# A change to a kernel

A Trainium2 kernel in raw Bass. Each change is traced through the code before it is run; then its result is given, and at the end why.

## The inputs

From the reference program:

~~~python
D_MODEL = 2048
BATCH = 1
SEQ = 512
DEPTH = 1
CHUNK = 64
D_MIX = D_MODEL
N_ATTN_HEADS = 16
HEAD_DIM = 64
D_ATTN = N_ATTN_HEADS * HEAD_DIM
D_RNN = D_MIX - D_ATTN
N_RNN_BLOCKS = 16
RNN_BLOCK = D_RNN // N_RNN_BLOCKS
RNN_CONV_W = 4
RG_C = 8.0
D_FF = 3 * D_MODEL
FFN_CONV_W = 3
Q_BLOCK = 128
EPS = 1e-6
D_IN = 3 * D_ATTN + N_ATTN_HEADS + 2 * D_RNN
SPLITS = (D_ATTN, 2 * D_ATTN, 3 * D_ATTN, 3 * D_ATTN + N_ATTN_HEADS, 3 * D_ATTN + N_ATTN_HEADS + D_RNN)
kernel_name = "fox_rglru_hymba_sandwich_block"
_drawn_inputs = setup_inputs
def setup_inputs(seed: int = 0) -> dict:
    key = jax.random.key(seed)
    ks = jax.random.split(key, 24)
    f32 = jnp.float32
    nrm = lambda k, shape, s: jax.random.normal(k, shape, f32) * s
    gain = lambda k, shape: 1.0 + 0.02 * jax.random.normal(k, shape, f32)
    L = DEPTH
    u = jax.random.uniform(ks[10], (L, D_RNN), f32, 0.9, 0.999)
    a0 = u ** (1.0 / RG_C)
    rg_lambda = jnp.log(a0) - jnp.log1p(-a0)
    return {
        "x": jax.random.normal(ks[0], (BATCH, SEQ, D_MODEL), f32),
        "norm_mix_pre": gain(ks[1], (L, D_MODEL)),
        "w_in": nrm(ks[2], (L, D_MODEL, D_IN), D_MODEL ** -0.5),
        "b_forget": 2.0 + 0.5 * jax.random.normal(ks[3], (L, N_ATTN_HEADS), f32),
        "conv_rnn_w": nrm(ks[4], (L, RNN_CONV_W, D_RNN), RNN_CONV_W ** -0.5),
        "conv_rnn_b": nrm(ks[5], (L, D_RNN), 0.01),
        "w_rg_a": nrm(ks[6], (L, N_RNN_BLOCKS, RNN_BLOCK, RNN_BLOCK), RNN_BLOCK ** -0.5),
        "b_rg_a": nrm(ks[7], (L, D_RNN), 0.01),
        "w_rg_x": nrm(ks[8], (L, N_RNN_BLOCKS, RNN_BLOCK, RNN_BLOCK), RNN_BLOCK ** -0.5),
        "b_rg_x": nrm(ks[9], (L, D_RNN), 0.01),
        "rg_lambda": rg_lambda,
        "norm_attn_out": gain(ks[11], (L, D_ATTN)),
        "norm_rnn_out": gain(ks[12], (L, D_RNN)),
        "w_out": nrm(ks[13], (L, D_MIX, D_MODEL), D_MIX ** -0.5),
        "norm_mix_post": gain(ks[14], (L, D_MODEL)),
        "norm_ffn_pre": gain(ks[15], (L, D_MODEL)),
        "w_gate": nrm(ks[16], (L, D_MODEL, D_FF), D_MODEL ** -0.5),
        "w_up": nrm(ks[17], (L, D_MODEL, D_FF), D_MODEL ** -0.5),
        "conv_ffn_w": nrm(ks[18], (L, FFN_CONV_W, D_FF), FFN_CONV_W ** -0.5),
        "conv_ffn_b": nrm(ks[19], (L, D_FF), 0.01),
        "w_down": nrm(ks[20], (L, D_FF, D_MODEL), D_FF ** -0.5),
        "norm_ffn_post": gain(ks[21], (L, D_MODEL)),
    }
def setup_inputs(seed=0):
    import zlib
    import numpy as np
    out = dict(_drawn_inputs(seed))
    spreads = {}
    factors = {'b_rg_a': 26.838,
     'b_rg_x': 8.0,
     'norm_attn_out': 16.333,
     'norm_rnn_out': 17.232,
     'norm_mix_post': 3.389,
     'norm_ffn_pre': 3.309,
     'conv_ffn_b': 22.862,
     'norm_ffn_post': 16.402}
    for name, (base, spread) in spreads.items():
        noise = np.random.default_rng([zlib.crc32(name.encode()), seed]).standard_normal(out[name].shape)
        drawn = base * np.exp(spread * noise) if base else spread * noise
        out[name] = __import__('jax').numpy.asarray(drawn.astype(out[name].dtype))
    for name, factor in factors.items():
        out[name] = (out[name] * factor).astype(out[name].dtype)
    return out
~~~

## The kernel

This version passes the check below. Parts that the changes do not touch are left out, as marked.

~~~python
from contextlib import ExitStack
import concourse.bass as bass
from concourse import mybir
F32 = mybir.dt.float32
F32R = mybir.dt.float32r
ALU = mybir.AluOpType
ACT = mybir.ActivationFunctionType
AXX = mybir.AxisListType.X
P = 128
S = 512
D = 2048
KT = D // P
DA = 1024
NP = DA // P
HD = 64
RG_C = 8.0
FF = 3 * D
FT = FF // P
QT = S // P
UK = 8
UW = UK * P
EPS = 1e-6
SCALE = HD ** -0.5
NEG = -1e30
PER_PAIR = 10
U_MIX = 2
# ... lines 27 to 33 stand in the diff
HS = S // 2
GROUPS = 4
PER_GROUP = FT // 2
NU = U_DOWN + GROUPS * PER_GROUP
N_OUT, N_FF, N_FAST, N_HID = U_OUT - U_MIX, U_FF - U_MIX, U_FAST - U_MIX, U_HID - U_MIX
CH = 3
CK = UK
PAIRS_OUT = KT // 2
ND = CH * PAIRS_OUT
NF = NS + ND
HT = FT // 2
T_PLACE = {0: 0, 2: 1, 4: 2, 5: 3, 3: 4, 1: 5, 6: 6}
ADD_BY_DVE = (15,)
ADD_BY_PE = (1, 3, 5, 8, 10, 13)
ADD_BY_POOL = (0, 2, 4, 6, 7, 9, 11, 12, 14)
UNSPLIT = {NS: (1, 2, 3, 4, 6), NS + 1: (6,), NS + PAIRS_OUT: (3, 4, 6), NS + 2 * PAIRS_OUT: (3, 4, 6)}
T_TURNS = (((0, -9), (5, 10), (1, 12), (2, 13), (3, 14), (4, 15), (6, 23)),
           ((0, 2), (1, 7), (2, 8), (5, 11), (3, 13), (4, 15), (6, 17)),
           ((0, 2), (1, 7), (2, 8), (5, 11), (3, 13), (4, 15), (6, 17)))
def split_here(i, n):
    return n not in UNSPLIT.get(i, ())
def splits(i, n):
    return N_FAST + 7 * i + n + 1 - sum(1 for j, left in UNSPLIT.items() for m in left if (j, m) <= (i, n))
# ... lines 57 to 88 left out
def at_least(eng, sem, value):
    if isinstance(value, int) and value <= 0:
        return
    eng.wait_ge(sem, value)
# ... lines 93 to 105 left out
def block_kernel(nc, xT, par_d, weights, gate_w, out):
# ... lines 107 to 110 left out
    with ExitStack() as ctx:
        def sb_in(stack, name, shape, dt=F32):
            return stack.enter_context(nc.sbuf_tensor(name, [P, *shape], dt))
        def sb(name, shape, dt=F32):
            return sb_in(ctx, name, shape, dt)
        def sem(name):
            return ctx.enter_context(nc.semaphore(name))
# ... lines 118 to 132 left out
        banks = [ctx.enter_context(nc.psum_tensor(f"bank{i}", [P, S], F32)) for i in range(8)]
        PJ, SB, PT = banks[0:2], banks[2:5], banks[5:8]
        HEAD_BANKS = (SB, PT)
        OUT_BANKS = ((SB[0], SB[1]), (SB[2], PJ[1]), (PJ[0], PT[0]), (PT[1], PT[2]))
# ... lines 137 to 201 left out
        tsum_f32 = sb_in(plain, "tsum_f32", [4, 2, UK, HS])
        plain.close()
        ffn = ExitStack()
        tsum = sb_in(ffn, "tsum", [4, 2, UK, HS], F32R)
# ... lines 206 to 214 left out
        gb = sb_in(ffn, "gb", [S + 2])
# ... lines 216 to 221 left out
        names = """par_landed hi_done split_done unit_used consts_set zeros_set
# ... lines 223 to 230 left out
            gate_taken tap_done conv_done gelu_done h_done x1_gained t_formed t_hi_done t_split
# ... lines 232 to 239 left out
        (par_landed, hi_done, split_done, unit_used, consts_set, zeros_set,
# ... lines 241 to 250 left out
         gate_taken, tap_done, conv_done, gelu_done, h_done, x1_gained, t_formed,
         t_hi_done, t_split,
# ... lines 253 to 290 left out
        def k_tiles(t):
            return t.rearrange("p (a b n) -> p a b n", b=2, n=P)
        def w_slot(q):
            k = (q + 2) % 3
            return (k_tiles(w_2[:, 0]), k_tiles(w_2[:, 1])) if k == 2 else (w_hi[k], w_lo[k])
        w3_hi, w3_lo = k_tiles(w_3[:, 0]), k_tiles(w_3[:, 1])
        def act_quadrant(r, n):
            c = slice(HS * n, HS * n + HS)
            return [a[:, UK * r:UK * r + UK, c] for a in (act_hi, act_lo, act_hi_f32, act_lo_f32)]
        def t_slot(t):
            return tsum[:, t, 0], tsum[:, t, 1], tsum_f32[:, t, 0], tsum_f32[:, t, 1]
        P00, P01, P10, P11 = [act_quadrant(r, n) for r in range(2) for n in range(2)]
        T0, T1, T2, T3 = [t_slot(t) for t in range(4)]
        OPERANDS = ((P00, T0, T1, T2, P10, P11, T3), (P01, P00, T0, T1, T2, P10, P11), (T3, P01, P00, T0, T1, T2, P10),
                    (P11, T3, P01, P00, T0, T1, P10))
        def operand(i, n):
            return OPERANDS[0 if i < NS else 1 + (i - NS) // PAIRS_OUT][n]
        def t_free_after(c, n):
            last = N_FAST + 7 * (NS - 1 + PAIRS_OUT * c)
            if n == 0:
                return last - 7 if c else N_FAST
            return last + 7 if c == CH - 1 and n == 6 else last + n
# ... lines 313 to 319 stand in the diff
        def in_two(t):
            return t.rearrange("p (a n) -> p a n", n=HS)
        def down_weights(i, r, kh):
            c, o = (i - NS) // PAIRS_OUT, (i - NS) % PAIRS_OUT
            u, n = U_DOWN + o // 2 * PER_GROUP + CK * c, o % 2 * 2 * P + r * P
            return weights[u:u + CK].rearrange("u p (t n) -> t p u n", t=2)[kh][:, :, n:n + P]
        def q_place(m):
            return (p1[:], pu[:]) if m < 2 else (sq[:, 0, 0:HS], sq[:, 0, HS:S])
        def in_k(t):
            return t.rearrange("p (u n) -> p u n", n=P)
        RAW_OF = (lambda i: raw[:, 0], lambda i: raw_s24[:], lambda i: raw_s1[:, i % 2], lambda i: raw_s3[:],
                  lambda i: raw[:, 1], lambda i: raw_s24[:], lambda i: raw_a22[:])
        block = ctx.enter_context(nc.Block())
        @block.sync
        def _(sp):
            sp.dma_start(par[:], par_d).then_inc(par_landed, 16)
            def x_in(c):
                k0, k1 = X_CHUNKS[c]
                sp.dma_start(x_sb[:, k0:k1], xT[:, k0:k1]).then_inc(x_landed[c], 16)
            def opening_unit(m):
                c = m * 2 * P
                if m > 1:
# ... lines 342 to 362 left out
            for h in range(2):
                sp.dma_start(f_raw[:, h * UK:h * UK + UK],
# ... lines 365 to 392 left out
            whole_units((N_FF + OPEN) // 2, N_FAST // 2)
            def weights_read(i, n):
                if split_here(i, n):
                    sp.wait_ge(split_done, splits(i, n))
                else:
                    sp.wait_ge(unit_used, N_FAST + 7 * i + n + 1)
                    if n == 2:
                        sp.wait_ge(s2_done, i + 1)
            for i in range(NF):
                u = U_FF + 4 * (PLAIN + i)
# ... lines 403 to 415 left out
                else:
                    sp.wait_ge(split_done, N_FAST - 1)
# ... lines 418 to 432 left out
                else:
                    sp.wait_ge(split_done, N_FAST)
# ... lines 435 to 446 left out
            for t in range(KT):
                sp.wait_ge(x1_stored, 16 * KT)
                sp.wait_ge(unit_used, N_FAST + 7 * (NF - 1) + 1 + t // 8)
# ... lines 450 to 460 left out
        def _(pool):
# ... lines 462 to 510 left out
            def store_pair(m):
                pool.wait_ge(h_done, 2 * m + 2)
# ... lines 513 to 550 left out
            def load_first_y():
                pool.wait_ge(h_done, FT)
# ... lines 553 to 557 left out
            def load_other_y():
                pool.wait_ge(unit_used, N_FAST + 7 * (NS + 2 * PAIRS_OUT - 1) + 6)
# ... lines 560 to 564 left out
            def add_to_s1(i):
                pool.wait_ge(s1_half[i % 2], i // 2 * 16 + 16)
                pool.dma_start(raw_s1[:, i % 2], weights[U_FF + 4 * (PLAIN + i) + 3], accum_op=ALU.add).then_inc(
                    s1_landed[i % 2], 16)
            def add_to_s3(i):
                pool.wait_ge(s3_half, 16 * i + 16)
                pool.dma_start(raw_s3[:], weights[U_FF + 4 * (PLAIN + i)], accum_op=ALU.add).then_inc(s3_landed, 16)
            for j in range(PLAIN - 2):
# ... lines 573 to 575 left out
            store_after(PLAIN - 2)
            add_to_s1(1)
            for i in range(NF):
# ... lines 579 to 587 left out
                if i >= NS - 1 and c < CH and o == 0:
                    for n in range(1, 3):
                        load_t(c, n)
                    if i == NS - 1:
                        store_after(PLAIN - 1 + i)
                    for n in range(3, 7):
                        load_t(c, n)
                elif i <= NS:
                    store_after(PLAIN - 1 + i)
# ... lines 597 to 609 left out
        def _(act):
            def split(u, s, more=MORE):
                act.wait_ge(raw_landed[s], (u - s) * 8 + (16 + more[s]))
                at_least(act, unit_used, u - 1)
                act.activation(w_hi[s], k_tiles(raw[:, s]), ACT.Copy).then_inc(hi_done, 1)
# ... lines 615 to 651 left out
            def v_his(p):
                act.wait_ge(vt_done, p)
                act.activation(v_hi, by_head(PJ[1]), ACT.Copy).then_inc(v_hi_done, 1)
# ... lines 655 to 664 left out
            def pair(p, first):
# ... lines 666 to 680 left out
                if first:
                    split(u + 5, 1, MORE_MIX)
                    high_of(q_hi, ev, q_taken, p, q_hi_done)
                    attention_low(p, PJ[0], PJ[1])
                    high_of(xc_hi, xc, xc_done, p, xc_hi_done)
                else:
# ... lines 687 to 689 left out
                    attention_low(p, PJ[0], PJ[1])
# ... lines 691 to 694 left out
                if first:
                    gates(p + 1, PT[0], PT[1])
                else:
                    gates(p + 1, PT[0], PT[1])
# ... lines 699 to 756 left out
            root(1, PT[2], std)
            act.wait_ge(f_done, 1)
            act.activation(w2[0:2 * NP], PJ[0][32:32 + 2 * NP], ACT.Copy).then_inc(f_low_done, 1)
# ... lines 760 to 765 left out
            gates(1, PT[0], PT[2])
# ... lines 767 to 769 left out
            for e, bank in enumerate((PT[0], PT[2])):
# ... lines 771 to 797 left out
            attention_low(NP, PJ[0], PT[0])
# ... lines 799 to 810 left out
            root(2, PT[1], rms_a[:], DA)
            root(3, PT[2], rms_b[:], DA)
# ... lines 813 to 846 left out
            def gelu_gate(j):
                act.wait_ge(conv_done, j + 1)
                act.activation(cv[:], cv[:], ACT.Gelu_apprx_tanh).then_inc(gelu_done, 1)
# ... lines 850 to 855 left out
            def gain_x1(k):
                act.wait_ge(act_split, AFTER_Y + k + KT // 2 + 1)
                for n in (k, k + KT // 2):
                    ins = act.activation(x1[:, n], x1[:, n], ACT.Copy, scale=col("g_ffn", n))
                ins.then_inc(x1_gained, 1)
            def t_hi(k):
                act.wait_ge(t_formed, k + 1)
                act.activation(tsum[:, :, 0, k], sq[:].rearrange("p a (b n) -> p (a b) n", n=HS), ACT.Copy).then_inc(
                    t_hi_done, 1)
            def last_tap(j):
                at_least(act, h_done, j)
                act.wait_ge(gate_taken, j + 1)
                act.activation(cv[:], gb[:, 2:2 + S], ACT.Identity, scale=col("ffn_w", j + 2 * FT),
                               bias=col("ffn_b", j)).then_inc(tap_done, 1)
            split(N_FF + 9, 1)
            act.wait_ge(x1_stored, 16 * KT)
            gain_x1(0)
            gain_x1(1)
            split(N_FF + 10, 0)
            gain_x1(2)
            gain_x1(3)
            split(N_FF + 11, 1)
            t_hi(0)
            split(N_FF + 12, 0)
# ... lines 880 to 915 stand in the diff
                    return
                if n == 0:
                    act.wait_ge(a11_landed, 16 * i + 16)
                elif n == 1:
                    act.wait_ge(s2_done, i + 1)
                elif n == 2:
                    wait_s1(act, i)
                elif n == 3:
                    wait_s3(act, i)
                elif n == 4:
                    act.wait_ge(a12_landed, 16 * i + 16)
                elif n == 5:
                    act.wait_ge(s4_done, i + 1)
                else:
                    act.wait_ge(a22_landed, 16 * i + 16)
                act.wait_ge(unit_used, N_FAST + q - 2)
                if q == 0:
                    act.wait_ge(t_formed, 8)
                act.activation(w_slot(q)[0], k_tiles(RAW_OF[n](i)), ACT.Copy).then_inc(hi_done, 1)
            def t_n_hi(c, n):
                act.wait_ge(t_landed[n], 16 * c + 16)
                hi, _, _, summed = operand(NS + PAIRS_OUT * c, n)
# ... lines 938 to 947 left out
            def y_square(k, done):
                act.wait_ge(done, NS + 2 * PAIRS_OUT + k // 2 + 1)
                at_least(act, yacc_added, k)
                act.activation(sq[:, 1], Y_TILES[k], ACT.Square).then_inc(ysq2_done, 1)
            hi(0, 0)
            last_tap(PLAIN - 1)
            hi(0, 1)
            for i in range(NF):
                j = PLAIN + i
# ... lines 957 to 960 left out
                if 0 < i <= NS:
                    last_tap(j - 1)
                hi(i, 3)
                act.wait_ge(unit_used, N_FAST + 7 * i + 1)
# ... lines 965 to 968 left out
                act.activation(p1[:], banks[2 + 3 * (i % 2)][:, 0:HS], ACT.Copy).then_inc(p1_copied, 1)
                hi(i, 4)
                if i <= NS:
                    gelu_gate(j - 1)
# ... lines 973 to 976 left out
                if NS <= i < NS + 2 * PAIRS_OUT:
                    n = i - NS
                    act.wait_ge(unit_used, N_FAST + 7 * i + 5)
                    if n == 0:
                        act.wait_ge(gate_taken, FT)
# ... lines 982 to 986 left out
                    act.activation(Y_STAGE[n % 2][0][:, 0:HS], banks[2 + 3 * (i % 2)][:, 0:HS], ACT.Copy).then_inc(
# ... lines 988 to 998 left out
            act.activation(cols[:, 0], banks[0][:, 0:QT], ACT.Sqrt, scale=1.0 / D).then_inc(root_done, 1)
            for n, t in enumerate(ADD_BY_PE):
                act.wait_ge(pe_added, n + 1)
                act.activation(x1_place(t), in_two(ADD_BANKS[n][:]), ACT.Copy).then_inc(taken_a, 1)
        @block.vector
        def _(dve):
            chain = Chain(dve, dve_chain)
            def split(u, s):
                dve.wait_ge(hi_done, u + 1)
                dve.tensor_tensor(w_lo[s], k_tiles(raw[:, s]), word(w_hi[s]), ALU.subtract).then_inc(split_done, 1)
# ... lines 1009 to 1047 left out
            def forget_logits():
                dve.wait_ge(f_low_done, 1)
                dve.tensor_tensor(v_t[0:H], PJ[0][0:H], w2[0:H], ALU.add).then_inc(f_taken, 1)
# ... lines 1051 to 1054 left out
            def forget_negabs():
                dve.wait_ge(f_done, 2)
                chain(dve.tensor_copy(f_x, PT[1][:, 0:H * QT]))
# ... lines 1058 to 1066 left out
            def forget_sums():
                dve.wait_ge(f_done, 3)
                dve.tensor_tensor_scan(tt[0:H], st[0:H], PT[1][0:H], 0.0, ALU.mult, ALU.subtract).then_inc(
# ... lines 1070 to 1104 left out
            def v_out(p):
                bank = SB[2] if isinstance(p, int) and p == 0 else PJ[1]
                dve.wait_ge(unit_used, p * PER_PAIR + 8)
                dve.tensor_tensor(v_t[:], bank[:], rms[:], ALU.mult).then_inc(v_taken, 1)
            def v_los(p):
                dve.wait_ge(v_hi_done, p)
                dve.tensor_tensor(v_lo, by_head(PJ[1]), word(v_hi), ALU.subtract).then_inc(v_split, 1)
# ... lines 1112 to 1146 left out
            def x_out(p):
                dve.wait_ge(unit_used, 5 if isinstance(p, int) and p == 0 else p * PER_PAIR + 2)
                dve.tensor_tensor(xr[:, 4:], PJ[1][:], rms[:], ALU.mult).then_inc(x_taken, 1)
# ... lines 1150 to 1168 left out
            def g_out(p):
                dve.wait_ge(unit_used, p * PER_PAIR)
                dve.wait_ge(k_split, p)
                dve.tensor_tensor(ev[:], PJ[0][:], rms[:], ALU.mult).then_inc(g_taken, 1)
            def pair(p, first):
# ... lines 1174 to 1205 left out
                if first:
                    low_of(q_lo, ev, q_hi, q_hi_done, p, q_split)
                    recurrent_out(p)
                    attention_out(p, PJ[0], PJ[1])
                    split(u + 6, 0)
                else:
# ... lines 1212 to 1214 left out
                    attention_out(p, PJ[0], PJ[1])
# ... lines 1216 to 1237 left out
            def add_x_squares(k0, k1):
                for k in range(k0, k1):
                    dve.wait_ge(sq_done, k + 1)
                    at_least(dve, sq_added, k - 1)
# ... lines 1242 to 1325 left out
            attention_out(NP, PJ[0], PT[0])
# ... lines 1327 to 1396 left out
            def scale_og(k):
                dve.tensor_tensor(og[:, k], og[:, k], PT[2][:], ALU.mult).then_inc(og_scaled, 1)
# ... lines 1399 to 1413 left out
            dve.tensor_tensor(og[:, 0, HS:S], og[:, 0, HS:S], PJ[1][:, HS:S], ALU.mult).then_inc(og_scaled, 1)
            dve.wait_ge(x1_hi_h0, 1)
            x1_lo_half(0).then_inc(x1_split_h0, 1)
            dve.wait_ge(og_scaled, 2)
            dve.tensor_tensor(x1[:, 0, HS:S], x1[:, 0, HS:S], og[:, 0, HS:S], ALU.add).then_inc(x1_done, 1)
            dve.wait_ge(spread_done, 3)
            scale_og(1)
            dve.wait_ge(act_hi_done, 2 * KT + 1)
            x1_lo_half(1).then_inc(act_split, 1)
            x1_tile(1)
            for k in range(2, 4):
                scale_og(k)
                x1_lo(k - 1)
                x1_tile(k)
            for k in range(4, KT):
                if k == KT - 2:
                    dve.wait_ge(o_done, KT + 1)
                    chain(dve.tensor_scalar(og[:, KT - 1, HS:S], o1[:, HS:S], col("g_post", KT - 1), None, ALU.mult))
                scale_og(k)
                x1_tile(k)
                x1_lo(k - 1)
                if k >= 4 and k % 2 == 0:
                    split(N_FF + k // 2, k // 2 % 2)
# ... lines 1437 to 1442 stand in the diff
                chain(dve.scalar_tensor_tensor(out=cv[:], in0=gb[:, 1:1 + S], scalar=col("ffn_w", j + FT), in1=cv[:],
                                               op0=ALU.mult, op1=ALU.add))
                dve.scalar_tensor_tensor(out=cv[:], in0=gb[:, 0:S], scalar=col("ffn_w", j), in1=cv[:],
                                         op0=ALU.mult, op1=ALU.add).then_inc(conv_done, 1)
            def h_slot_free(j):
                if j > 1:
                    dve.wait_ge((te_stored, t3_stored)[j % 2], 16 * (j // 2))
            def t_of_pair(m):
                e, o = h_out[:, 0], h_out[:, 1]
                qa, qb = q_place(m)
                if m:
                    dve.wait_ge(tq_stored, 32 * m)
                dve.wait_ge(h_done, 2 * m + 2)
                dve.tensor_tensor(qa, o[:, HS:], e[:, HS:], ALU.subtract)
                dve.tensor_tensor(e[:, HS:], e[:, 0:HS], e[:, HS:], ALU.subtract).then_inc(te_ready, 1)
                dve.wait_ge(te_ready, m + 1)
                dve.scalar_tensor_tensor(out=qb, in0=o[:, HS:], scalar=-1.0, in1=e[:, HS:], op0=ALU.mult,
                                         op1=ALU.subtract).then_inc(tq_ready, 1)
            def t3_of_pair(m):
                dve.wait_ge(to_stored, 16 * m + 16)
                dve.wait_ge(tq_ready, m + 1)
                o = h_out[:, 1]
                dve.scalar_tensor_tensor(out=o[:, 0:HS], in0=q_place(m)[1], scalar=-1.0, in1=o[:, 0:HS], op0=ALU.mult,
                                         op1=ALU.subtract).then_inc(t3_ready, 1)
            def t_after(j):
                if j % 2:
                    t_of_pair(j // 2)
                elif j:
                    t3_of_pair(j // 2 - 1)
            def up_tile(j, bank, used):
                dve.wait_ge(unit_used, used)
                dve.wait_ge(gelu_done, j + 1)
                h_slot_free(j)
                dve.tensor_tensor(h_out[:, j % 2], bank[:], cv[:], ALU.mult).then_inc(h_done, 1)
# ... lines 1477 to 1489 left out
            t_f32 = sq[:].rearrange("p a (b n) -> p (a b) n", n=HS)
            def t_form(k):
                dve.wait_ge(x1_gained, k + 1)
                at_least(dve, t_split, k)
                b11, b12 = quadrant(k, 0), quadrant(k, 1)
                b21, b22 = quadrant(k + KT // 2, 0), quadrant(k + KT // 2, 1)
                chain(dve.tensor_tensor(t_f32[:, 1], b11, b12, ALU.subtract))
                dve.tensor_tensor(t_f32[:, 2], b22, b12, ALU.subtract)
                chain(dve.scalar_tensor_tensor(out=t_f32[:, 0], in0=b22, scalar=-1.0, in1=t_f32[:, 1], op0=ALU.mult,
                                               op1=ALU.subtract))
                dve.scalar_tensor_tensor(out=t_f32[:, 3], in0=t_f32[:, 0], scalar=-1.0, in1=b21, op0=ALU.mult,
                                         op1=ALU.subtract).then_inc(t_formed, 1)
            def t_lo(k):
                dve.wait_ge(t_hi_done, k + 1)
                dve.tensor_tensor(tsum[:, :, 1, k], t_f32, word(tsum[:, :, 0, k]), ALU.subtract).then_inc(t_split, 1)
            def open_used(j, part):
                return N_FF + (OPEN if j < 2 else 4 * j + 2 + 2 * part)
            split(N_FF + 11, 1)
            t_form(0)
            t_lo(0)
            t_form(1)
            split(N_FF + 12, 0)
# ... lines 1512 to 1561 stand in the diff
                    return
                hi, lo = w_slot(q)
                dve.wait_ge(hi_done, splits(i, n))
                dve.tensor_tensor(lo, k_tiles(RAW_OF[n](i)), word(hi), ALU.subtract).then_inc(split_done, 1)
            def regions(i):
                return [b[:, 0:HS] for b in banks[2 + 3 * (i % 2):5 + 3 * (i % 2)]]
            def form_s2(i):
                wait_s1(dve, i)
                dve.wait_ge(a11_landed, 16 * i + 16)
                dve.tensor_tensor(raw_s24[:], raw_s1[:, i % 2], raw[:, 0], ALU.add).then_inc(s2_done, 1)
            def form_s4(i):
                dve.wait_ge(a12_landed, 16 * i + 16)
                dve.wait_ge(s2_done, i + 1)
                dve.tensor_tensor(raw_s24[:], raw_s24[:], raw[:, 1], ALU.add).then_inc(s4_done, 1)
            def fast_h(j, i):
                dve.wait_ge(gelu_done, j + 1)
                dve.wait_ge(c21_done, i + 1)
                h_slot_free(j)
                dve.scalar_tensor_tensor(out=h_out[:, j % 2], in0=up[:], scalar=-1.0, in1=cv[:], op0=ALU.mult,
                                         op1=ALU.mult).then_inc(h_done, 1)
            def t_n_lo(c, n):
                dve.wait_ge(th_done, t_splits(c, n))
                for i in range(NS + PAIRS_OUT * c, NS + PAIRS_OUT * c + 2):
                    if not split_here(i, n):
                        dve.wait_ge(unit_used, N_FAST + 7 * i + n + 1)
# ... lines 1587 to 1600 left out
            def c21_of(i):
                dve.wait_ge(unit_used, N_FAST + 7 * i + 7)
# ... lines 1603 to 1612 left out
            def first_of_b(i):
                b = regions(i)[1]
                dve.wait_ge(p1_copied, i + 1)
                if i < NS + 2 * PAIRS_OUT:
                    if i == 0:
                        dve.wait_ge(tq_stored, 64)
                    dve.wait_ge(unit_used, N_FAST + 7 * i + 2)
# ... lines 1620 to 1626 left out
                dve.wait_ge(unit_used, N_FAST + 7 * i + 2)
                dve.tensor_tensor(ya[:, HS:], ya[:, HS:], b, ALU.add).then_inc(pu_done, 1)
            def c22_of(i):
                _, b, c = regions(i)
                dve.wait_ge(unit_used, N_FAST + 7 * i + 4)
# ... lines 1632 to 1645 left out
            def c11_of(i):
# ... lines 1647 to 1649 left out
                dve.wait_ge(unit_used, N_FAST + 7 * i + 5)
# ... lines 1651 to 1655 left out
            def c12_of(i):
                c = regions(i)[2]
                dve.wait_ge(unit_used, N_FAST + 7 * i + 6)
                dve.wait_ge(pu_done, i + 1)
                if i < NS:
                    dve.tensor_tensor(pu[:], c, pu[:], ALU.add).then_inc(c12_done, 1)
                    dve.wait_ge(c12_done, i + 1)
                    dve.wait_ge(c11_taken, i + 1)
                    dve.tensor_tensor(gb[:, 2 + HS:], pu[:], rms[:, HS:], ALU.mult).then_inc(gate_taken, 1)
                elif i < NS + 2 * PAIRS_OUT:
                    dve.tensor_tensor(Y_STAGE[(i - NS) % 2][0][:, HS:], c, pu[:], ALU.add).then_inc(c12_done, 1)
                else:
                    y = y_pair(i)[0][:, HS:]
                    dve.tensor_tensor(y, y, c, ALU.add).then_inc(c12_done, 1)
            def stage_free(i):
                n = i - NS
                if n == 1:
                    dve.wait_ge(te_stored, 16 * HT)
                    dve.wait_ge(t3_stored, 16 * HT)
                elif 1 < n < 2 * PAIRS_OUT:
                    dve.wait_ge(y_stored[n % 2], 32 * (n // 2))
            def add_y_square(k):
# ... lines 1678 to 1684 stand in the diff
            lo(0, 1)
            for i in range(NF):
                j = PLAIN + i
                square = 2 * (i - 1 - NS - 2 * PAIRS_OUT)
                if i:
                    c21_of(i - 1)
                lo(i, 2)
                if i == NS + 1:
                    t_after(FT)
                if square >= 0:
                    add_y_square(square)
                if 0 < i <= NS:
                    taps(j - 1)
                lo(i, 3)
                first_of_b(i)
# ... lines 1700 to 1709 stand in the diff
                lo(i, 5)
                stage_free(i)
                c22_of(i)
                lo(i, 6)
                c11_of(i)
                if i + 1 < NF:
                    form_s2(i + 1)
                lo(i + 1, 0)
                c12_of(i)
                lo(i + 1, 1)
            dve.wait_ge(ysq2_done, KT - 2 + 1)
            dve.wait_ge(yacc_added, KT - 2)
            dve.tensor_tensor(acc[:, HS:], acc[:, HS:], pu[:], ALU.add).then_inc(yacc_added, 1)
            dve.wait_ge(ysq2_done, KT - 2 + 3)
            dve.wait_ge(yacc_added, KT - 1)
            dve.tensor_tensor(acc[:], acc[:], sq[:, 1], ALU.add).then_inc(yacc_added, 1)
            c21_of(NF - 1)
            dve.wait_ge(root_done, 1)
            chain(dve.reciprocal(cols[:, 1], cols[:, 0]))
            diag, shape = raw_s24[:, 0:S], [P, QT // 2, P]
            for n in range(2):
                dve.tensor_tensor(diag[:, HS * n:HS * n + HS].rearrange("p (a b) -> p a b", a=QT // 2),
# ... lines 1732 to 1736 left out
            for t in range(KT):
                y = Y_TILES[t]
                dve.scalar_tensor_tensor(out=y, in0=y, scalar=col("g_ffn_post", t), in1=banks[1][:], op0=ALU.mult,
# ... lines 1740 to 1744 left out
        def _(pe):
# ... lines 1746 to 1759 left out
            def unit(u, s, half, bank, start, stop, each=None, middle=None):
                pe.wait_ge(split_done, u + 1)
                for i in range(UK):
                    k = half * UK + i
                    if each:
                        each(k)
                    if middle and i == UK // 2:
                        middle()
                    last = by_tokens(bank, w_tile(s, i), k, start and i == 0, stop and i == UK - 1)
                last.then_inc(unit_used, 1)
            def unit_by_tokens(u, s, half, bank, start, stop, middle=None):
                pe.wait_ge(split_done, u + 1)
                for n in range(2):
# ... lines 1773 to 1775 left out
                    for i in range(UK):
                        k = half * UK + i
                        last = product(bank[:, c], w_tile(s, i), (act_hi[:, k, c], act_lo[:, k, c]),
                                       start and n == 0 and i == 0, stop and n == 1 and i == UK - 1, True)
                last.then_inc(unit_used, 1)
            def tile(u, bank, between=None, middle=None, middle2=None):
                unit_by_tokens(u, 0, 0, bank, True, False, middle)
                if between:
                    between()
                unit_by_tokens(u + 1, 1, 1, bank, False, True, middle2)
# ... lines 1786 to 1808 left out
            def transposes(n, e):
                pe.wait_ge(probs_ready, n + 1)
                at_least(pe, pt_split, n * 3)
# ... lines 1812 to 1827 left out
            def v_transposes(p):
                pe.wait_ge(v_taken, p)
                for j in range(QT):
                    last = pe.transpose(PJ[1][:, P * j:P * j + P], v_t[:, P * j:P * j + P], ident[:])
# ... lines 1832 to 1838 left out
            def pair_gates(p):
                pe.wait_ge(pt_split, p * 6)
                gates(p, PT[0], PT[1])
# ... lines 1842 to 1846 left out
            def pair(p, first):
                u = p * PER_PAIR
                pe.wait_ge(v_split, p)
                if first:
                    transposes(0, 0)
                    tile(u, PJ[1])
                    pe.wait_ge(pt_split, p * 6 - 3)
                    tile(u + 2, SB[0], middle=lambda: transposes(p * 2 - 1, 1))
                else:
                    tile(u, PJ[1])
# ... lines 1857 to 1860 left out
                values(p * 2 - 2, 0, PJ[0])
                pe.wait_ge(x_taken, p + 1)
                values(p * 2 - 1, 1, PJ[1])
# ... lines 1864 to 1868 left out
                tile(u + 6, PJ[1], middle=lambda: pair_scores(p))
                transposes(p * 2, 0)
                tile(u + 8, PJ[0], middle=lambda: v_transposes(p + 1))
# ... lines 1872 to 1876 left out
            def opening_unit(m):
                for kt in range(2):
# ... lines 1879 to 1884 left out
                    for i, bank in enumerate((SB[0], SB[1], PJ[1], SB[2])):
                        last = by_tokens(bank, w_tile(m % 2, 2 * i + kt), k, k == 0, False)
                last.then_inc(unit_used, 1)
            def forget(k0, k1):
                for k in range(k0, k1):
                    w = f_w[:, k].rearrange("p a n -> p (a n)")
                    pe.matmul(PJ[0][0:64], w, act_hi[:, k], start=k == 0, stop=False)
                    last = pe.matmul(PJ[0][0:64], w, act_lo[:, k], start=False, stop=k == KT - 1)
                return last
            def forget_lift():
                pe.wait_ge(f_ready, 1)
                for j in range(QT):
                    last = pe.transpose(PT[1][:, 2 * NP * j:2 * NP * j + 2 * NP], v_t[0:2 * NP, P * j:P * j + P],
                                        ident[0:2 * NP, 0:2 * NP])
                last.then_inc(f_done, 1)
            def forget_back():
                pe.wait_ge(f_ready, 3)
                for j in range(QT):
                    last = pe.transpose(PT[1][0:2 * NP, P * j:P * j + P], f_x[:, 2 * NP * j:2 * NP * j + 2 * NP], ident[:])
# ... lines 1904 to 1911 left out
            keep_busy(18, PT[2])
# ... lines 1913 to 1915 left out
            unit(4, 0, 1, PJ[1], False, True, after_split(0))
            pe.wait_ge(wf_split, 1)
            forget(0, UK)
            pe.wait_ge(sq_added, KT)
            channel_sum(PT[2], acc[:], acc_b[:])
            forget(UK, KT).then_inc(f_done, 1)
# ... lines 1922 to 1925 left out
            gates(0, PT[0], PT[2])
# ... lines 1927 to 1929 left out
            for e, bank in enumerate((PT[0], PT[2])):
# ... lines 1931 to 1934 left out
            tile(8, PJ[0], middle=first_scores, middle2=lambda: v_transposes(1))
# ... lines 1936 to 1943 left out
            def out_opening(c, j):
                k = OUT_OPEN[c][j]
                y_split(k)
                for i in range(2):
                    last = by_tokens(OUT_BANKS[i][k // UK], w_tile(c % 2, 4 * i + j), k, k % UK == 0, k % UK == UK - 1)
                return last
            def sums_of_y():
                pe.wait_ge(ynorm_ready, 2)
                channel_sum(PT[1], acc[:])
                channel_sum(PT[2], acc_b[:])
            pe.wait_ge(v_split, NP)
            pe.wait_ge(pt_split, 6 * NP - 3)
            for c in range(3):
                pe.wait_ge(split_done, N_OUT + c + 1)
                for j in range(4):
# ... lines 1959 to 1961 left out
                    if c == 2 and j == 1:
                        pe.wait_ge(g_taken, NP)
                        values(2 * NP - 2, 0, PJ[0])
                        values(2 * NP - 1, 1, PT[0])
# ... lines 1966 to 1971 left out
            for k in range(UK):
                last = by_tokens(PJ[0], w_tile(0, k), k, k == 0, k == UK - 1)
            last.then_inc(unit_used, 1)
            pe.wait_ge(split_done, N_OUT + 6)
            for k in range(UK, KT):
# ... lines 1977 to 1979 left out
                i = k - UK
                last = by_tokens(PT[0], (w3_hi[:, i // 2, i % 2], w3_lo[:, i // 2, i % 2]), k, k == UK, k == KT - 1)
# ... lines 1982 to 1998 left out
            for n, bank in enumerate((OUT_BANKS[3][1], LAST_BANK)):
                c = slice(HS * n, HS * n + HS)
                for i in range(UK):
                    last = product(bank[:, c], w_tile(1, i), (act_hi[:, UK + i, c], act_lo[:, UK + i, c]), i == 0,
                                   i == UK - 1)
# ... lines 2004 to 2017 left out
            keep_busy(3, PJ[0])
            spread(SB[2], 1, slice(0, HS))
            spread(PJ[1], 2, slice(HS, S))
            spread(PT[2], 2, slice(0, S))
            pe.wait_ge(wo_taken, KT + 1)
            for m in range(OPEN):
                pe.wait_ge(split_done, N_FF + m + 1)
                for kt in range(2):
                    k = 2 * m + kt
                    if k == 0:
                        pe.wait_ge(x1_split_h0, 1)
                        for i, bank in enumerate((SB[0], SB[1], PT[0], PT[1])):
                            half_by_tokens(bank, w_tile(0, 2 * i), 0, 0, True, False)
                        pe.wait_ge(act_split, AFTER_Y + 1)
                        for i, bank in enumerate((SB[0], SB[1], PT[0], PT[1])):
                            last = half_by_tokens(bank, w_tile(0, 2 * i), 0, 1, True, False)
                        continue
                    pe.wait_ge(act_split, AFTER_Y + k + 1)
                    for i, bank in enumerate((SB[0], SB[1], PT[0], PT[1])):
                        last = by_tokens(bank, w_tile(m % 2, 2 * i + kt), k, False, k == KT - 1)
                last.then_inc(unit_used, 1)
            def x1_sum():
                pe.wait_ge(x1sum_ready, 1)
                channel_sum(SB[2], acc[:])
            tile(N_FF + 8, PJ[0])
            tile(N_FF + 10, PJ[1], between=x1_sum)
            tile(N_FF + 12, PT[2])
            pe.wait_ge(std_done, 5)
            tile(N_FF + 14, SB[2])
            pe.wait_ge(gate_taken, 3)
# ... lines 2048 to 2057 stand in the diff
                pe.wait_ge(split_done, splits(i, n))
                if i >= NS:
                    pe.wait_ge(tn_split, t_splits((i - NS) // PAIRS_OUT, n))
                for k in range(UK):
                    last = product(region, (hi[:, k // 2, k % 2], lo[:, k // 2, k % 2]), (t_hi[:, k], t_lo[:, k]),
                                   start and k == 0, k == UK - 1, not start)
                last.then_inc(unit_used, 1)
            def unsplit_product(i, n, region, start):
                w, summed = k_tiles(RAW_OF[n](i)), operand(i, n)[3]
                if n == 2:
                    wait_s1(pe, i)
                elif n == 3:
                    wait_s3(pe, i)
                else:
                    landed, each = {0: (a11_landed, 16), 1: (s2_done, 1), 4: (a12_landed, 16), 6: (a22_landed, 16)}[n]
                    pe.wait_ge(landed, each * (i + 1))
                pe.wait_ge(t_landed[n], 16 * ((i - NS) // PAIRS_OUT) + 16)
                for k in range(UK):
                    last = pe.matmul(region, w[:, k // 2, k % 2], summed[:, k], start=start and k == 0, stop=k == UK - 1,
                                     skip_group_check=not start)
                last.then_inc(unit_used, 1)
            def one_product(i, n, region, start):
                if split_here(i, n):
# ... lines 2081 to 2098 stand in the diff
                elif i:
                    pe.wait_ge(gate_taken, 4)
                else:
                    pe.wait_ge(h_done, 4)
                one_product(i, 2, c, True)
                pe.wait_ge(pu_done, i + 1)
                one_product(i, 3, b, False)
                pe.wait_ge(p1_copied, i + 1)
                one_product(i, 4, a, False)
                pe.wait_ge(c22_done, i + 1)
                one_product(i, 5, c, False)
                one_product(i, 6, b, False)
            def column_sums(src, j0, j1, stop):
                for j in range(j0, j1):
                    last = pe.matmul(banks[0][:, j:j + 1], src[:, P * (j - j0):P * (j - j0) + P], ones[:, 0:1],
                                     start=src is acc and j == 0, stop=stop, skip_group_check=True)
                return last
            def place_x1(n):
                pe.matmul(in_two(ADD_BANKS[n][:]), ident[:], x1_place(ADD_BY_PE[n]), start=True, stop=False)
            pe.wait_ge(yacc_added, KT)
            column_sums(acc, 0, QT, False)
            pe.wait_ge(x1_back, 16 * KT)
# ... lines 2121 to 2125 left out
            for n in range(2):
                c = slice(HS * n, HS * n + HS)
                pe.wait_ge(diag_done, 3 + n)
                pe.matmul(banks[1][:, c], ones[:], raw_s24[:, c], start=True, stop=True).then_inc(spread_done, 1)
            place_x1(2)
            pe.wait_ge(c21_done, NF)
            for n, t in enumerate(ADD_BY_PE):
                pe.wait_ge(z_done, t + 1)
                pe.matmul(ADD_BANKS[n][:], ident[:], Y_TILES[t], start=False, stop=True).then_inc(pe_added, 1)
                if n + 3 < len(ADD_BY_PE):
                    place_x1(n + 3)
def kernel(x, norm_mix_pre, w_in, b_forget, conv_rnn_w, conv_rnn_b, w_rg_a, b_rg_a, w_rg_x, b_rg_x, rg_lambda,
# ... lines 2138 to 2155 left out
    def units(w):
        w = np.asarray(w)
        return w.reshape(2, UK, P, -1, P).transpose(3, 0, 2, 1, 4).reshape(-1, 2, P, UW)
    win = np.asarray(w_in)[0]
    f0, x0 = 3 * DA, 3 * DA + 2 * NP
    weights[0:2].reshape(2, P, UK, P)[:, :, :, 0:2 * NP] = win[:, f0:x0].reshape(2, UK, P, 2 * NP).transpose(0, 2, 1, 3)
# ... lines 2162 to 2183 left out
~~~

## The check

Each version is built for the chip and then run in the instruction-level simulator with its race detector on. The run must end, and the outputs must be finite and agree with the reference within bounds. A version can fail by a data race, a semaphore race, a deadlock, NaN or inf, wrong values, a read of memory that it has not written, or a refusal by the build. The simulator fills memory that was never written with NaN and refuses most reads of bytes that still belong to an earlier tile.

## Change 1, to the kernel above

~~~diff
--- before.py
+++ after.py
@@ -27,7 +27,7 @@
 U_OUT = U_MIX + PER_PAIR * NP
 U_FF = U_OUT + 2 * KT
 U_DOWN = U_FF + 4 * FT
-PLAIN = 6
+PLAIN = 5
 NS = FT - PLAIN
 U_FAST = U_FF + 4 * PLAIN
 U_HID = U_FAST + 7 * NS
@@ -313,7 +313,7 @@
         t2_flat = tsum_f32[:, 2].rearrange("p a k n -> p (a k n)")
         Y_TILES = [gb[:, 0:S], cv[:], up[:], sq[:, 0]] + [t2_flat[:, S * t:S * t + S] for t in range(8)] + [
             h_out[:, 0], h_out[:, 1], y_rest[:], rms[:]]
-        ADD_BANKS = (banks[2], banks[3], banks[4], banks[5], banks[7], banks[6])
+        ADD_BANKS = (banks[5], banks[6], banks[7], banks[2], banks[4], banks[3])
         Y_STAGE = ((rms[:], y_rest[:]), (h_out[:, 0], h_out[:, 1]))
         def x1_place(t):
             return (P11, T3)[t // 8][2 + t // 4 % 2][:, t % 4 * 2:t % 4 * 2 + 2]
@@ -880,36 +880,30 @@
             root(5, SB[2], acc[:])
             gain_x1(4)
             t_hi(1)
-            last_tap(0)
             gain_x1(5)
             split(N_FF + 13, 1)
+            last_tap(0)
+            split(N_FF + 14, 0)
             gelu_gate(0)
+            t_hi(2)
             last_tap(1)
-            split(N_FF + 14, 0)
+            split(N_FF + 15, 1)
             gelu_gate(1)
-            t_hi(2)
             last_tap(2)
-            split(N_FF + 15, 1)
+            gain_x1(6)
+            split(N_FF + 16, 0)
             gelu_gate(2)
-            gain_x1(6)
             last_tap(3)
-            split(N_FF + 16, 0)
+            split(N_FF + 17, 1)
             t_hi(3)
             gelu_gate(3)
             gain_x1(7)
-            split(N_FF + 17, 1)
+            split(N_FF + 18, 0)
             t_hi(4)
-            split(N_FF + 18, 0)
+            split(N_FF + 19, 1)
             t_hi(5)
-            split(N_FF + 19, 1)
-            last_tap(4)
             t_hi(6)
-            split(N_FF + 20, 0)
             t_hi(7)
-            gelu_gate(4)
-            split(N_FF + 21, 1)
-            split(N_FF + 22, 0)
-            split(N_FF + 23, 1)
             def product_hi(i, n):
                 q = 7 * i + n
                 if not split_here(i, n):
@@ -1437,6 +1431,7 @@
             x1_lo(KT - 1)
             def gate_in(j, bank, used):
                 dve.wait_ge(unit_used, used)
+                at_least(dve, conv_done, j)
                 dve.tensor_tensor(gb[:, 2:], bank[:], rms[:], ALU.mult).then_inc(gate_taken, 1)
             def taps(j):
                 dve.wait_ge(tap_done, j + 1)
@@ -1512,50 +1507,43 @@
             invert_root(5, rms[:], acc[:], 4)
             chain(dve.memset(gb[:, 0:2], 0.0))
             gate_in(0, SB[0], open_used(0, 0))
+            split(N_FF + 13, 1)
+            taps(0)
             t_lo(1)
-            taps(0)
-            split(N_FF + 13, 1)
+            gate_in(1, PT[0], open_used(1, 0))
+            t_form(2)
+            split(N_FF + 14, 0)
             up_tile(0, SB[1], open_used(0, 1))
             t_after(0)
-            gate_in(1, PT[0], open_used(1, 0))
-            t_form(2)
+            t_lo(2)
             taps(1)
-            split(N_FF + 14, 0)
+            split(N_FF + 15, 1)
+            gate_in(2, PJ[0], open_used(2, 0))
             up_tile(1, PT[1], open_used(1, 1))
             t_after(1)
-            gate_in(2, PJ[0], open_used(2, 0))
-            t_lo(2)
             taps(2)
-            split(N_FF + 15, 1)
+            split(N_FF + 16, 0)
+            gate_in(3, PT[2], open_used(3, 0))
             up_tile(2, PJ[1], open_used(2, 1))
             t_after(2)
-            gate_in(3, PT[2], open_used(3, 0))
             t_form(3)
             taps(3)
-            split(N_FF + 16, 0)
+            split(N_FF + 17, 1)
             t_lo(3)
-            t_form(4)
-            split(N_FF + 17, 1)
             up_tile(3, SB[2], open_used(3, 1))
             t_after(3)
+            t_form(4)
+            split(N_FF + 18, 0)
             t_lo(4)
             t_form(5)
-            split(N_FF + 18, 0)
+            split(N_FF + 19, 1)
             t_lo(5)
             t_form(6)
-            split(N_FF + 19, 1)
-            gate_in(4, PJ[0], open_used(4, 0))
             t_lo(6)
+            t3_of_pair(1)
             t_form(7)
-            taps(4)
-            split(N_FF + 20, 0)
             t_lo(7)
-            split(N_FF + 21, 1)
-            up_tile(4, PJ[1], open_used(4, 1))
-            t_after(4)
             dve.scalar_tensor_tensor(out=acc[:], in0=acc[:], scalar=EPS * D / P, in1=acc[:], op0=ALU.mult, op1=ALU.mult)
-            split(N_FF + 22, 0)
-            split(N_FF + 23, 1)
             def product_lo(i, n):
                 q = 7 * i + n
                 if not split_here(i, n):
@@ -1678,7 +1666,7 @@
                 dve.wait_ge(ysq2_done, k + 1)
                 at_least(dve, yacc_added, k)
                 dve.tensor_tensor(acc[:], acc[:], sq[:, 1], ALU.add).then_inc(yacc_added, 1)
-            gate_in(PLAIN - 1, PT[0], N_FAST - 2)
+            gate_in(PLAIN - 1, PJ[0], N_FAST - 2)
             form_s2(0)
             lo(0, 0)
             taps(PLAIN - 1)
@@ -1700,10 +1688,10 @@
                 form_s4(i)
                 lo(i, 4)
                 if i == 0:
-                    up_tile(PLAIN - 1, PT[1], N_FAST)
+                    up_tile(PLAIN - 1, PJ[1], N_FAST)
                 elif i <= NS:
                     fast_h(j - 1, i - 1)
-                if i <= NS:
+                if 0 < i <= NS:
                     t_after(j - 1)
                 if square >= 0:
                     add_y_square(square + 1)
@@ -2048,10 +2036,6 @@
             tile(N_FF + 16, PJ[0])
             pe.wait_ge(h_done, 3)
             tile(N_FF + 18, PJ[1])
-            pe.wait_ge(gate_taken, 2)
-            tile(N_FF + 20, PT[0])
-            pe.wait_ge(h_done, 2)
-            tile(N_FF + 22, PT[1])
             def fast_product(i, n, region, start):
                 hi, lo = w_slot(7 * i + n)
                 t_hi, t_lo = operand(i, n)[0:2]
@@ -2081,18 +2065,19 @@
                     fast_product(i, n, region, start)
                 else:
                     unsplit_product(i, n, region, start)
-            pe.wait_ge(t_split, UK)
             for i in range(NF):
                 a, b, c = [bank[:, 0:HS] for bank in banks[2 + 3 * (i % 2):5 + 3 * (i % 2)]]
                 if i > 1:
                     pe.wait_ge(c11_taken, i - 1)
                 else:
-                    pe.wait_ge(gate_taken, (1, PLAIN)[i])
+                    pe.wait_ge(gate_taken, (1, 2)[i])
                 one_product(i, 0, a, True)
                 if i > 1:
                     pe.wait_ge(c21_done, i - 1)
                 else:
-                    pe.wait_ge(h_done, (1, PLAIN)[i])
+                    pe.wait_ge(h_done, (1, 2)[i])
+                if i == 0:
+                    pe.wait_ge(t_split, UK)
                 one_product(i, 1, b, True)
                 if i > 1:
                     pe.wait_ge(c12_done, i - 1)
~~~

### Trace

1. Hunks in order.
 - `PLAIN` 6→5, so NS = 48−5 = 43, NF = 43+24 = 67, N_FAST = N_FF+20 (it was +24).
 - `ADD_BANKS` goes from banks 2,3,4,5,7,6 to 5,6,7,2,4,3.
 - ACT prologue: `last_tap`, `gelu_gate`, `t_hi`, `gain_x1` and `split` are reordered; tile 4's tap and gelu and splits N_FF+20..23 leave.
 - `gate_in` gains a wait on `conv_done`.
 - DVE prologue: reordered; splits 20..23, `gate_in(4)` and `up_tile(4)` leave; `t3_of_pair(1)` comes before `t_form(7)`.
 - Loop entry: `gate_in(PLAIN-1, PJ[0])`, `up_tile(PLAIN-1, PJ[1])`, and `t_after` only for i > 0.
 - PE: tiles N_FF+20 and +22 and their two waits leave; thresholds become (1, 2); `t_split` is awaited after product 0.

2. Unit numbers. The opening covers 8 units (OPEN = 8 follows from `tile(N_FF + 8, PJ[0])`). Tile 2 takes +8 (PJ0) and +10 (PJ1), tile 3 takes +12 (PT2) and +14 (SB2), tile 4 takes +16 (PJ0) and +18 (PJ1). The last unit is N_FF+19, so N_FAST = N_FF+20 agrees. `gate_in(4, PJ[0], N_FAST - 2)` waits through N_FF+17, the end of tile N_FF+16. `up_tile(4, PJ[1], N_FAST)` waits for the last unit. Both name the banks PE filled.

3. Does removing PE's `gate_taken 2` and `h_done 2` expose PT0 and PT1? At i=1 regions a and b are banks 5 and 6, PT0 and PT1, which hold gate 1 and up 1. `gate_in(1)` raises `gate_taken` to 2 and `up_tile(1)` raises `h_done` to 2; `(1, 2)[i]` waits for exactly those. Region c is PT2, read by `gate_in(3)`, and `pe.wait_ge(gate_taken, 4)` covers it. At i=0, SB0 waits on 1, SB1 on h_done 1, SB2 (up 3) on h_done 4. PJ0 before tile +16 has gate_taken 3, PJ1 before +18 has h_done 3. No bank is written under a reader.

4. `t_split` after product 0: `OPERANDS[0][0]` is P00, made from `act_hi`/`act_lo`, which PE already awaited in the opening. T0 is first read by product 1, after the wait. Slot w_2 for q=0 is filled only after `act.wait_ge(t_formed, 8)` and is read after `split_done`.

5. `gb` is rewritten earlier: `gate_in(1)` now precedes `up_tile(0)`. Readers of the old `gb` are `last_tap(0)` on ACT and two DVE taps. `taps(0)` waited `tap_done` 1, and the new `at_least(dve, conv_done, j)` waits for the second tap. For j=4 the value is 4, reached by `taps(3)`. `cv` is protected by `at_least(act, h_done, j)` in `last_tap`: `last_tap(1)` needs h_done 1 from `up_tile(0)`.

6. Can ACT and DVE block each other in the new order? First trips: DVE `gate_in(0)`, then `split(13)` needs ACT's split 13, which precedes `last_tap(0)` and needs unit_used N_FF+12 only (split 11, already made). `taps(0)` needs `last_tap(0)`. `t_lo(1)` needs `t_hi(1)`, whose `t_form(1)` is earlier. `gate_in(1)`, `t_form(2)`, split 14: ACT made its half straight after `last_tap(0)`. `up_tile(0)` needs gelu 0; ACT's next, `t_hi(2)`, needs `t_form(2)`, done. ACT `last_tap(1)` needs h_done 1 and gate_taken 2, both issued before `taps(1)`.

7. Middle: split 15 is ready; `gate_in(2)`, `up_tile(1)` with gelu 1, then ACT `last_tap(2)` with h_done 2 and gate_taken 3, then `taps(2)`. Split 16 needs unit_used N_FF+15. `gate_in(3)` and `up_tile(2)` follow; ACT `last_tap(3)` needs h_done 3 and gate_taken 4. `t_form(3)` has x1_gained 4; `taps(3)`, split 17, `t_lo(3)` after `t_hi(3)`, `up_tile(3)` after gelu 3. End: `t_form(4)`, split 18, `t_hi(4)`, `t_lo(4)`, and so on; `t_form(7)` needs `gain_x1(7)`, already before split 18 on ACT. These two queues have no cycle.

8. T-sum parity. For j=1, `t_after` runs pair 0; j=2 its t3; j=3 pair 1; t3 of pair 1 is now explicit, and the `0 < i` guard skips j=4 so it is not run twice. At i=1, `t_after(5)` runs pair 2 with h_done 6, the count after `up_tile(4)` and `fast_h(5, 0)`. At i=43 `t_after(47)`, at NS+1 `t_after(48)`. All 24 pairs are covered once. `up_tile(4)` writes h_out 0 after te_stored 32, and `fast_h(5, 0)` writes h_out 1 after t3_stored 32. For pair 2, `sq[:, 0]` is free since `t_lo(7)` waited `t_hi_done` 8 on the same queue.

9. Could `t3_of_pair(1)` hang? It needs to_stored 32, whose pool store would presumably now fall at `store_after(PLAIN - 2)`, j=3, after the `for j in range(PLAIN - 2)` loop. The pool lines between, 573 to 575, and the bodies of the stores are left out. If pool there waited on something that needs `t_form(7)`, a cycle would exist. The visible SP waits at this point, split_done N_FAST-1 and N_FAST, are met by split 19, issued before `t3_of_pair(1)`. No printed line closes a cycle; this stays the open risk.

10. p1 and pu at i=0: `first_of_b(0)` waits tq_stored 64, two pairs of 32, and pairs 0 and 1 are exactly those placed in p1/pu. `t3_of_pair(1)` read pu earlier on the same DVE queue. ACT's p1 waits are among lines left out.

11. Slots. q=1 uses w_hi[0], last used by unit N_FF+18; `unit_used >= N_FAST + q - 2` = N_FF+19 means that unit is done. q=2 uses slot 1 with N_FAST, after unit N_FF+19. Raw slots are released by the splits whose counts follow N_FAST.

12. Tail parity. NF−1 = 66 is even, so the last regions are banks 2,3,4, where 65 used 5,6,7. `place_x1(0..2)` now uses 5,6,7, whose last DVE reader, `c21_of(65)`, runs in trip 66, before DVE brings yacc_added to KT. Banks 2,4,3 are filled only after `c21_done` NF. The swap keeps each role a, b, c. `Y_STAGE`, `UNSPLIT` and down weights index i−NS; raw_s1 uses i%2 on both sides in the printed lines, so odd NS does no harm there.

13. Forecast: the counts, banks and slots all move consistently with five plain tiles. The riskiest new access is PE's earlier write into PT0/PT1 at i=1, closed by `(1, 2)[i]` on `gate_taken` and `h_done`. The chief doubt is a hang at `t3_of_pair(1)` through unseen pool lines. The version is expected to pass.

Verdict before the run: it passes the check (chance of passing: 73 in 100).

### Result

The version passed the check. It also gave the right result on a Trainium2 chip.

## Why change 1 passed

A near version failed with a data race:

~~~text
RaceCondition: Single-core race (core 0)
WRITE(gb) without proper synchronization with prior op READ(gb) which is DVE instruction #936, but this WRITE is only synchronized with DVE instructions through #935.
Prior Instruction I-6146 : DVE TensorScalarPtr wait:S[dve_chain]>=297 out=[dt.float32@cv_set:[[512, 128], [1, 512]]] in=[dt.float32@gb_set:[[514, 128], [1, 512]], dt.float32@par_set+128:[[337, 128], [1, 1]], dt.float32@cv_set:[[512, 128], [1, 512]]] op0=AluOpType.mult reverse0=False op1=AluOpType.add reverse1=False apply_transpose=False is_tensor_scalar_addr=False is_scalar_tensor_tensor=True is_tensor_tensor_scan=False negate_second_output=False  update:S[conv_done]++1
[cut]
~~~

From that version to this one:

~~~diff
--- before.py
+++ after.py
@@ -1432,4 +1432,5 @@
             def gate_in(j, bank, used):
                 dve.wait_ge(unit_used, used)
+                at_least(dve, conv_done, j)
                 dve.tensor_tensor(gb[:, 2:], bank[:], rms[:], ALU.mult).then_inc(gate_taken, 1)
             def taps(j):
@@ -1508,6 +1509,6 @@
             gate_in(0, SB[0], open_used(0, 0))
             split(N_FF + 13, 1)
+            taps(0)
             t_lo(1)
-            taps(0)
             gate_in(1, PT[0], open_used(1, 0))
             t_form(2)
@@ -1517,11 +1518,11 @@
             t_lo(2)
             taps(1)
+            split(N_FF + 15, 1)
             gate_in(2, PJ[0], open_used(2, 0))
-            split(N_FF + 15, 1)
             up_tile(1, PT[1], open_used(1, 1))
             t_after(1)
             taps(2)
+            split(N_FF + 16, 0)
             gate_in(3, PT[2], open_used(3, 0))
-            split(N_FF + 16, 0)
             up_tile(2, PJ[1], open_used(2, 1))
             t_after(2)
@@ -1540,4 +1541,5 @@
             t_form(6)
             t_lo(6)
+            t3_of_pair(1)
             t_form(7)
             t_lo(7)
@@ -1690,5 +1692,5 @@
                 elif i <= NS:
                     fast_h(j - 1, i - 1)
-                if i <= NS:
+                if 0 < i <= NS:
                     t_after(j - 1)
                 if square >= 0:
~~~

The place most easily broken was `gb`. This change puts `gate_in(1)`, `gate_in(2)` and `gate_in(3)` ahead of `up_tile(0)`, `up_tile(1)` and `up_tile(2)`. The previous tile's second tap reads `gb[:, 0:S]` on the same engine and raises `conv_done`. In the kernel before the change, `up_tile` stood between them: its wait on `gelu_done` followed ACT's wait on `conv_done`, which ordered the tap before the next write of `gb`.

In this version `at_least(dve, conv_done, j)` does that directly; for `gate_in(4)` it needs 4, which `taps(3)` supplies.

The near version lacked the line and had `gate_in(1)`, `gate_in(2)` and `gate_in(3)` right behind the taps of the tile before. The message's READ is DVE #936, with `in=` naming `gb_set` and update `conv_done`, so it is the second tap; the WRITE of `gb` was ordered only through #935. The writer's tile is not named; likely `gate_in(1)`. The moved `taps(0)` and splits put work between tap and wait; the wait does the ordering.

The message shows that queue order alone did not order this DVE write of `gb[:, 2:]` after the earlier DVE read of `gb[:, 0:S]`. It does not show this for every such pair: in `t_of_pair` one DVE instruction reads `e[:, HS:]` and the next overwrites it with no wait between, and this version passed. The Trainium skill measures only the read-after-write case.

`t3_of_pair(1)` before the loop reads `pu` ahead of `first_of_b(0)`; in the near order `first_of_b(0)` came first and had likely overwritten `pu` by then, but the race was reported instead and that order was not run alone.

The trace in hindsight. The forecast was right. Step 5 decided it: the readers of `gb` and the new `conv_done` wait, though step 13 named PT0/PT1 as the riskiest access.

Step 6 is false in "needs unit_used N_FF+12 only": ACT's `split` first waits on `raw_landed[s]`, whose loads are partly left out.

Steps 8 and 10 leaned on "the same queue"; the printed order is stronger: PE waits `t_split` 8 before product 1, and `first_of_b(0)` waits `unit_used` N_FAST + 2, which follows `t_lo(7)` and `t3_of_pair(1)`.

Step 9 rested on left-out pool lines; the pass settles that hang doubt for the version run.

To carry over. When reordering lets a DVE write of a buffer move ahead of an instruction whose wait had indirectly covered an earlier DVE read of it, check that a wait or an explicit drain before the write still covers that last read, as the wait on `conv_done` does here.
